# Attention value projection: fused high/low weight matmuls over one combined split-weight ring, full-bank accumulators, and scaling shared between ScalarE and VectorE

A Trainium2 kernel in raw Bass, reviewed for correctness before it was run.

## The reference

~~~python
import jax, jax.numpy as jnp
from jax import lax
import numpy as np
D_MODEL = 1024
BATCH = 1
SEQ = 256
DEPTH = 2
N_MIXERS = 2
N_HEADS = 16
HEAD_DIM = D_MODEL // N_HEADS
MOBA_BLOCK = 256
MOBA_TOPK = 3
Q_CHUNK = 128
POOL_WINDOWS = (2, 4, 8, 16)
N_POOL_GROUPS = len(POOL_WINDOWS)
POOL_GROUP_DIM = D_MODEL // N_POOL_GROUPS
D_FF = ((8 * D_MODEL // 3 + 127) // 128) * 128
N_ATTN_LAYERS = (DEPTH + N_MIXERS - 1) // N_MIXERS
N_POOL_LAYERS = DEPTH // N_MIXERS
EPS = 1e-6
NEG = -1e30
kernel_name = "hybrid_moba_pool_macaron"
def rmsnorm(x, g):
    xf = x.astype(jnp.float32)
    y = xf * lax.rsqrt(jnp.mean(xf * xf, axis=-1, keepdims=True) + EPS)
    return (y * g.astype(jnp.float32)).astype(x.dtype)
def swiglu(h, w_gate, w_up, w_down):
    return (jax.nn.silu(h @ w_gate) * (h @ w_up)) @ w_down
def alibi_slopes(n_heads):
    return jnp.exp2(-8.0 * jnp.arange(1, n_heads + 1, dtype=jnp.float32) / n_heads)
def moba_attention(h, w_qkv, w_o):
    B, S, D = h.shape
    H, dh, BS = N_HEADS, HEAD_DIM, MOBA_BLOCK
    qkv = h @ w_qkv
    q, k, v = jnp.split(qkv, 3, axis=-1)
    q = q.reshape(B, S, H, dh).astype(jnp.float32) * (dh ** -0.5)
    k = k.reshape(B, S, H, dh).astype(jnp.float32)
    v = v.reshape(B, S, H, dh).astype(jnp.float32)
    nb = -(-S // BS)
    pad = nb * BS - S
    k_pad = jnp.pad(k, ((0, 0), (0, pad), (0, 0), (0, 0)))
    v_pad = jnp.pad(v, ((0, 0), (0, pad), (0, 0), (0, 0)))
    k_blk = k_pad.reshape(B, nb, BS, H, dh).transpose(0, 3, 1, 2, 4)
    v_blk = v_pad.reshape(B, nb, BS, H, dh).transpose(0, 3, 1, 2, 4)
    k_mean = jnp.mean(k_blk, axis=3)
    slopes = alibi_slopes(H)
    n_sel = min(MOBA_TOPK, nb)
    b_ix = jnp.arange(B)[:, None, None, None]
    h_ix = jnp.arange(H)[None, None, :, None]
    def chunk(ci):
        t0 = ci * Q_CHUNK
        qc = lax.dynamic_slice_in_dim(q, t0, Q_CHUNK, axis=1)
        tpos = t0 + jnp.arange(Q_CHUNK, dtype=jnp.int32)
        j = t0 // BS
        gate = jnp.einsum('bchd,bhnd->bchn', qc, k_mean)
        gate = jnp.where(jnp.arange(nb) < j, gate, NEG)
        _, sel = lax.top_k(gate, n_sel)
        valid = jnp.arange(n_sel) < j
        kg = k_blk[b_ix, h_ix, sel]
        vg = v_blk[b_ix, h_ix, sel]
        kpos_sel = sel[..., None] * BS + jnp.arange(BS, dtype=jnp.int32)
        dist_sel = (tpos[None, :, None, None, None] - kpos_sel).astype(jnp.float32)
        s_sel = jnp.einsum('bchd,bchksd->bchks', qc, kg)
        s_sel = s_sel - slopes[None, None, :, None, None] * dist_sel
        s_sel = jnp.where(valid[None, None, None, :, None], s_sel, NEG)
        k_own = lax.dynamic_slice_in_dim(k_pad, j * BS, BS, axis=1)
        v_own = lax.dynamic_slice_in_dim(v_pad, j * BS, BS, axis=1)
        kpos_own = j * BS + jnp.arange(BS, dtype=jnp.int32)
        dist_own = tpos[:, None] - kpos_own[None, :]
        s_own = jnp.einsum('bchd,bshd->bchs', qc, k_own)
        s_own = s_own - slopes[None, None, :, None] * dist_own.astype(jnp.float32)[None, :, None, :]
        s_own = jnp.where((dist_own >= 0)[None, :, None, :], s_own, NEG)
        scores = jnp.concatenate([s_sel.reshape(B, Q_CHUNK, H, n_sel * BS), s_own], axis=-1)
        p = jax.nn.softmax(scores, axis=-1)
        p_sel = p[..., :n_sel * BS].reshape(B, Q_CHUNK, H, n_sel, BS)
        o = (jnp.einsum('bchks,bchksd->bchd', p_sel, vg)
             + jnp.einsum('bchs,bshd->bchd', p[..., n_sel * BS:], v_own))
        return o
    outs = lax.map(chunk, jnp.arange(S // Q_CHUNK, dtype=jnp.int32))
    o = outs.transpose(1, 0, 2, 3, 4).reshape(B, S, D).astype(h.dtype)
    return o @ w_o
def pool_mixer(h, w_pool, scale):
    B, S, D = h.shape
    G = POOL_GROUP_DIM
    hf = h.astype(jnp.float32)
    csum = jnp.concatenate([jnp.zeros((B, 1, D), jnp.float32), lax.cumsum(hf, axis=1)], axis=1)
    t = jnp.arange(S, dtype=jnp.int32)
    groups = []
    for g, w in enumerate(POOL_WINDOWS):
        c = csum[:, :, g * G:(g + 1) * G]
        lo = jnp.maximum(t + 1 - w, 0)
        win_sum = c[:, 1:] - c[:, lo]
        cnt = jnp.minimum(t + 1, w).astype(jnp.float32)
        groups.append(win_sum / cnt[None, :, None] - hf[:, :, g * G:(g + 1) * G])
    y = jnp.stack(groups, axis=2).astype(h.dtype)
    y = jnp.einsum('bsgc,gce->bsge', y, w_pool).reshape(B, S, D)
    return y * scale
def setup_inputs(seed: int = 0) -> dict:
    key = jax.random.key(seed)
    ks = jax.random.split(key, 11)
    f32 = jnp.float32
    x = jax.random.normal(ks[0], (BATCH, SEQ, D_MODEL), f32)
    ln_gains = 1.0 + 0.02 * jax.random.normal(ks[1], (DEPTH, 3, D_MODEL), f32)
    ffn_w_gate = jax.random.normal(ks[2], (DEPTH, 2, D_MODEL, D_FF), f32) * D_MODEL ** -0.5
    ffn_w_up = jax.random.normal(ks[3], (DEPTH, 2, D_MODEL, D_FF), f32) * D_MODEL ** -0.5
    ffn_w_down = jax.random.normal(ks[4], (DEPTH, 2, D_FF, D_MODEL), f32) * D_FF ** -0.5
    attn_w_qkv = jax.random.normal(ks[5], (N_ATTN_LAYERS, D_MODEL, 3 * D_MODEL), f32) * D_MODEL ** -0.5
    attn_w_o = jax.random.normal(ks[6], (N_ATTN_LAYERS, D_MODEL, D_MODEL), f32) * D_MODEL ** -0.5
    pool_w = jax.random.normal(ks[7], (N_POOL_LAYERS, N_POOL_GROUPS, POOL_GROUP_DIM, POOL_GROUP_DIM), f32) * POOL_GROUP_DIM ** -0.5
    pool_scale = 1.0 + 0.1 * jax.random.normal(ks[8], (N_POOL_LAYERS, D_MODEL), f32)
    final_gain = 1.0 + 0.02 * jax.random.normal(ks[9], (D_MODEL,), f32)
    return {"x": x, "ln_gains": ln_gains, "ffn_w_gate": ffn_w_gate, "ffn_w_up": ffn_w_up,
            "ffn_w_down": ffn_w_down, "attn_w_qkv": attn_w_qkv, "attn_w_o": attn_w_o,
            "pool_w": pool_w, "pool_scale": pool_scale, "final_gain": final_gain}
def reference(x, ln_gains, ffn_w_gate, ffn_w_up, ffn_w_down, attn_w_qkv, attn_w_o, pool_w, pool_scale, final_gain):
    for i in range(DEPTH):
        h = rmsnorm(x, ln_gains[i, 0])
        x = x + 0.5 * swiglu(h, ffn_w_gate[i, 0], ffn_w_up[i, 0], ffn_w_down[i, 0])
        h = rmsnorm(x, ln_gains[i, 1])
        m = i // N_MIXERS
        if i % N_MIXERS == 0:
            x = x + moba_attention(h, attn_w_qkv[m], attn_w_o[m])
        else:
            x = x + pool_mixer(h, pool_w[m], pool_scale[m])
        h = rmsnorm(x, ln_gains[i, 2])
        x = x + 0.5 * swiglu(h, ffn_w_gate[i, 1], ffn_w_up[i, 1], ffn_w_down[i, 1])
    return rmsnorm(x, final_gain)
_drawn_inputs = setup_inputs
def setup_inputs(seed=0):
    import zlib
    import numpy as np
    out = dict(_drawn_inputs(seed))
    spreads = {}
    factors = {}
    for name, (base, spread) in spreads.items():
        noise = np.random.default_rng([zlib.crc32(name.encode()), seed]).standard_normal(out[name].shape)
        drawn = base * np.exp(spread * noise) if base else spread * noise
        out[name] = __import__('jax').numpy.asarray(drawn.astype(out[name].dtype))
    for name, factor in factors.items():
        out[name] = (out[name] * factor).astype(out[name].dtype)
    return out
~~~

## The kernel before

This version passed the check below.

Parts that the change does not touch are left out, as marked.

~~~python
from contextlib import ExitStack
import concourse.bass as bass
from concourse import mybir
def build_trunk(nc, x_in, ln_gains, w_gate, w_up, w_down, w_qkv, w_o, pool_w, pool_scale, final_gain, out):
    f32 = mybir.dt.float32
    f32r = mybir.dt.float32r
    ALU = mybir.AluOpType
    ACT = mybir.ActivationFunctionType
    AX = mybir.AxisListType
    P = 128
    SEQ, D = x_in.shape[1], x_in.shape[2]
    F = w_gate.shape[3]
    DC = D // P
    FC = F // P
    TT = SEQ // P
    DB = DC // 2
    GW = 256
    GM = GW // P
    GROUPS = F // GW
    HD = 64
    HEADS = D // HD
    QH = GW // HD
    QUADS = HEADS // QH
    WINDOWS = (2, 4, 8, 16)
    NPG = len(WINDOWS)
    EPS = 1e-6
    NEG = -1e30
    ROWS = DC * GW
    RAW = 3
    FIRST = 3
    STEPS = ((0,), (1,), (2, 3), (4, 5), (6, 7))
    PAIRS = ((0, 1), (2, 3), (4, 5), (6, 7))
    SPL = 4
    EARLY = 6
    DOWN_CHUNKS = [min(DC, FC - c) for c in range(0, FC, DC)]
    OW = 512
    TK = ROWS // OW
    TOKEN_CHUNKS = [min(TK, FC - c) for c in range(0, FC, TK)]
    assert F % GW == 0 and SEQ == 2 * P and GM * D == ROWS and D == 2 * OW
    GU_TILES = 2 * GROUPS
    DOWN_TILES = DB * len(DOWN_CHUNKS)
    assert DOWN_TILES == 2 * len(TOKEN_CHUNKS)
    FFN_TILES = GU_TILES + DOWN_TILES
    ATT_TILES = 4 * QUADS
    COUNTS = 3 + 3 * NPG
    CONSTS = COUNTS + 1 + 5 + NPG * 3 * TT
# ... lines 47 to 50 left out
    TILES = FFN3 + FFN_TILES
    FFN_BASE = (FFN0, FFN1, FFN2, FFN3)
    FFN_NORM = (0, 2, 3, 5)
    NEXT_NORM = (1, 3, 4)
    FOLDS = (0, 1, 2, 3, 4, 5)
    FIRST_HALF = (0, 0, 1, 0)
    def gu_half(f, j):
        return 4 * ((j + FIRST_HALF[f]) % 2)
    def down_bank(f, d):
        return (gu_half(f, GROUPS) + d) % 8
    def first_pieces(n):
        return STEPS if n == 0 else PAIRS
    def step_of(k):
        return [s for s, ks in enumerate(STEPS) if k in ks][0]
    def step_tiles(s):
        return [(n, s if n == 0 else s - 1) for n in range(FIRST) if n == 0 or s]
    def stats_bank(norm):
        return {0: 7, 1: 4, 2: 7, 3: 3, 4: 4, 5: 7}[norm]
    ctx = ExitStack()
    with ctx:
        def sb(name, shape, dt=f32):
            return ctx.enter_context(nc.sbuf_tensor(name, shape, dt))
        def sem(name):
            return ctx.enter_context(nc.semaphore(name))
        raw = sb("raw", [P, RAW, ROWS])
        w_hi = sb("w_hi", [P, SPL, ROWS], f32r)
        w_lo = sb("w_lo", [P, SPL, ROWS], f32r)
        x = sb("x", [P, DC, SEQ])
        xg = sb("xg", [P, DC, 2, SEQ], f32r)
        xg_hi, xg_lo = xg[:, :, 0, :], xg[:, :, 1, :]
        h_all = sb("h_all", [P, FC, 2, SEQ], f32r)
        o_hi, o_lo = h_all[:, 0:DC, 0, :], h_all[:, 0:DC, 1, :]
        NORM_ROWS = 6 * DC
        gains_rows = sb("gains_rows", [NORM_ROWS, P])
        late_rows = sb("late_rows", [DC, P])
        gains = sb("gains", [P, 64])
        ident = sb("ident", [P, P])
        ones = sb("ones", [P, P])
        table = sb("table", [P, 2])
        sq_sum = sb("sq_sum", [P, SEQ])
        mean = sb("mean", [P, SEQ + TT])
        rms_sq = sb("rms_sq", [P, SEQ + TT])
        rstd = sb("rstd", [P, SEQ + TT])
        rstd_t = rstd[:, 0:SEQ]
        rstd_p = rstd[:, SEQ:SEQ + TT]
        half_rstd = sb("half_rstd", [P, SEQ])
        scratch = sb("scratch", [P, 4, GM * SEQ])
        g_sb, s_sb, u_sb, h_sb = [scratch[:, c, :].rearrange("p (m t) -> p m t", m=GM) for c in range(4)]
# ... lines 99 to 101 left out
        SC = 3 * P
# ... lines 103 to 117 left out
        psum = ctx.enter_context(nc.psum_tensor("psum", [P, 8, 2 * SEQ], f32))
# ... lines 119 to 131 left out
        ACT_COLS = 3 * P
# ... lines 133 to 169 left out
        x_T = sem("x_T")
        wo_pair = sem("wo_pair")
        pool_pair = sem("pool_pair")
        pooled = sem("pooled")
        pool_product = sem("pool_product")
        x_done = sem("x_done")
        xg_hi_done = sem("xg_hi_done")
        xg_lo_done = sem("xg_lo_done")
        sq_done = sem("sq_done")
        sq_added = sem("sq_added")
        sq_sum_done = sem("sq_sum_done")
        stats_done = sem("stats_done")
        inv_mean_done = sem("inv_mean_done")
        root_done = sem("root_done")
        newton = sem("newton")
        rstd_done = sem("rstd_done")
        half_rstd_done = sem("half_rstd_done")
        gains_T = sem("gains_T")
        gains_done = sem("gains_done")
        qkv_scaled = sem("qkv_scaled")
        first_v = sem("first_v")
        qk_corr = sem("qk_corr")
        qk_sum = sem("qk_sum")
        score_done = sem("score_done")
        score_biased = sem("score_biased")
        max_done = sem("max_done")
        exp_done = sem("exp_done")
        inv_done = sem("inv_done")
        prob_done = sem("prob_done")
        probT_done = sem("probT_done")
        probT_copied = sem("probT_copied")
        pv_done = sem("pv_done")
        o_hi_done = sem("o_hi_done")
        o_lo_done = sem("o_lo_done")
        inv_cnt_done = sem("inv_cnt_done")
        pool_u_scaled = [sem(f"pool_u_scaled{t}") for t in range(TT)]
        last_but_one_squared = sem("last_but_one_squared")
        last_but_one_added = sem("last_but_one_added")
        gain_loaded = sem("gain_loaded")
        token_sum = sem("token_sum")
        token_half = sem("token_half")
        x_tok_T = sem("x_tok_T")
        x_tok_copied = sem("x_tok_copied")
# ... lines 213 to 223 left out
        poolw_v = pool_w.rearrange("l g (m p) e -> l p g m e", p=P)
        def col_tile(ring, n):
            return ring[:, n % SPL, :].rearrange("p (k f) -> p k f", k=DC)
        def row_tile(ring, n):
# ... lines 228 to 232 left out
        def token_cols(ring, n, chunks):
            return ring[:, 0:chunks * OW].rearrange("p (s k f) -> p k s f", s=2, k=chunks)
        def tile_size(n):
            for f, n0 in enumerate(FFN_BASE):
                at = n - n0 - GU_TILES
                if 0 <= at < DOWN_TILES:
                    if f == 3:
                        return TOKEN_CHUNKS[at % len(TOKEN_CHUNKS)] * OW
                    return DOWN_CHUNKS[at % len(DOWN_CHUNKS)] * GW
            return ROWS
        def loads(n):
            return n // RAW + 1 + len([i for i in range(token_tile(0, 0), n + 1) if i % RAW == n % RAW])
        GAIN_COL = [0, DC, 2 * DC, 3 * DC, 4 * DC, 5 * DC]
        POOL_SCALE_COL = 6 * DC
        def gain(norm, d):
            return gains[:, GAIN_COL[norm] + d:GAIN_COL[norm] + d + 1]
        def head_bank(quad, hh):
            return (4, 5, 6, 7)[hh] if quad < QUADS - 1 else (1, 2, 0, 3)[hh]
        def o_bank(quad):
            return 3 if quad < QUADS - 1 else 1
        def v_acc(j, t):
            return psum[:, 0, t * GW:(t + 1) * GW] if j else psum[:, 6 + t, 0:GW]
        def qk_acc(s):
            return psum[:, 2 * s:2 * s + 2, :]
        def wait_y(eng, f, d):
            if d % 2 == 0:
                eng.wait_ge(y_done, DB * f + d // 2 + 1)
            else:
                eng.wait_ge(tile_used, down_tile(f, d // 2, len(DOWN_CHUNKS) - 1) + 1)
        def wait_pair(eng, norm, c):
            if norm == 2:
                if c < DB - 1:
                    eng.wait_ge(wo_pair, c + 1)
                else:
                    eng.wait_ge(tile_used, FFN1)
            else:
                if c < DB - 1:
                    eng.wait_ge(pool_pair, c + 1)
                else:
                    eng.wait_ge(pooled, 1)
        block = ctx.enter_context(nc.Block())
        @block.sync
        def _(sp):
# ... lines 276 to 342 left out
        def _(pool):
            built = [0]
            def step(ins):
                built[0] += 1
                ins.then_inc(consts_built, 1)
                pool.wait_ge(consts_built, built[0])
            step(pool.memset(ident[:, :], 0.0))
            step(pool.affine_select(out=ident[:, :], in_=ident[:, :], compare_op=ALU.not_equal, fill=1.0,
# ... lines 351 to 380 left out
        def _(pe):
# ... lines 382 to 410 left out
            def ffn(f):
# ... lines 412 to 473 left out
                def token_down_last():
# ... lines 475 to 478 left out
                    for s, out in enumerate((token_acc(1, 1)[:, 0:GW], last_share)):
                        if s == 1:
                            pe.wait_ge(x_tok_copied, 1)
                        for c in range(TOKEN_CHUNKS[part]):
# ... lines 483 to 485 left out
                            last = mm(out, h_all[:, k, 1, toks], hi[:, c, s, :], stop=(k == FC - 1))
                        last.then_inc(tile_used if s else token_half, 1)
                if f == 0:
                    for s in range(len(STEPS)):
# ... lines 490 to 543 left out
            def x_transposes(s):
# ... lines 545 to 551 left out
                last.then_inc(x_T, 1)
            pe.wait_ge(consts_built, 2)
            def idle_transposes(count):
                for _ in range(count):
# ... lines 556 to 563 left out
            idle_transposes(3)
            pe.wait_ge(consts_built, 3)
            pe.wait_ge(gains_done, 1)
            ffn(0)
            def column_product(n, banks, norm=None, stats_norm=None):
                hi, lo = col_tile(w_hi, n), col_tile(w_lo, n)
                for k in range(DC):
# ... lines 571 to 574 left out
                    last = split_products([(banks[m], hi[:, k, m * P:(m + 1) * P], lo[:, k, m * P:(m + 1) * P],
                                            xg[:, k], k == 0, k == DC - 1) for m in range(GM)])
                last.then_inc(tile_used, 1)
            def row_product(n, src_hi, src_lo, first=False, final=False, halfway=None):
                hi, lo = row_tile(w_hi, n), row_tile(w_lo, n)
                for d in range(DC):
                    if halfway and d == DC // 2:
                        halfway()
                    for m in range(GM):
                        cols = slice(d * P, (d + 1) * P)
                        last = passes(y_acc(d), hi[:, m, cols], lo[:, m, cols], src_hi[:, m, :], src_lo[:, m, :],
                                      start=(first and m == 0 and d % 2 == 0), stop=(final and m == GM - 1))
                    if final and d % 2 and d < DC - 1:
                        last.then_inc(wo_pair, 1)
                last.then_inc(tile_used, 1)
            def qkv_tile(j, s, norm=None, stats_norm=None):
                n = ATT0 + 3 * j + s
                weights(n)
                if s == 0:
                    if j:
                        pe.wait_ge(qkv_scaled, 3 * j)
                    else:
                        pe.wait_ge(x_done, DC + 6)
                elif s == 1:
                    if j > 1:
                        pe.wait_ge(o_lo_done, j - 1)
                elif j:
                    pe.wait_ge(qkv_scaled, 3 * j + 1)
                if s < 2:
                    column_product(n, (2 * s, 2 * s + 1), norm, stats_norm)
                    return
                hi, lo = col_tile(w_hi, n), col_tile(w_lo, n)
                for t in range(TT):
                    toks = slice(t * P, (t + 1) * P)
                    for k in range(DC):
                        out = v_acc(j, t)
                        mm(out, xg_hi[:, k, toks], hi[:, k, :], start=(k == 0))
                        mm(out, xg_hi[:, k, toks], lo[:, k, :])
                        last = mm(out, xg_lo[:, k, toks], hi[:, k, :], stop=(k == DC - 1))
                    if j == 0 and t == 0:
                        last.then_inc(first_v, 1)
                last.then_inc(tile_used, 1)
            def out_tile(j, halfway=None):
                n = ATT0 + 3 * QUADS + j
                weights(n)
                pe.wait_ge(o_lo_done, j + 1)
                chunks = slice(GM * j, GM * (j + 1))
                row_product(n, o_hi[:, chunks, :], o_lo[:, chunks, :], first=(j == 0), final=(j == QUADS - 1),
                            halfway=halfway)
            def head_rows(hh):
                return slice(HD * (hh % 2), HD * (hh % 2) + HD)
            def scores(j, half):
                heads = (2 * half, 2 * half + 1)
                if half == 0:
                    pe.wait_ge(qkv_scaled, 3 * j + 2)
                elif j == 0:
                    pe.wait_ge(qkv_scaled, 3)
                elif j == QUADS - 1:
                    pe.wait_ge(o_lo_done, j)
                    pe.wait_ge(qkv_scaled, 3 * QUADS)
                for hh in heads:
                    H = QH * j + hh
                    if H >= QH:
                        pe.wait_ge(probT_copied, H - QH + 1)
                for q, keys, cols in ((slice(0, P), slice(0, P), slice(0, P)),
                                      (slice(P, SEQ), slice(0, SEQ), slice(P, SC))):
                    for hh in heads:
                        last = mm(bank(head_bank(j, hh))[:, cols], q_sb[head_rows(hh), j % 2, half, q],
                                                k_sb[head_rows(hh), j % 2, half, keys], start=True, stop=True)
                last.then_inc(score_done, 2)
            def transposes(j, half):
                for hh in (2 * half, 2 * half + 1):
                    H = QH * j + hh
                    pe.wait_ge(prob_done, H + 1)
                    s = bank(head_bank(j, hh))
                    for b in range(3):
                        last = nc.tensor.transpose(s[:, b * P:(b + 1) * P], prob[:, hh, b * P:(b + 1) * P],
                                                   ident[:, :])
                    last.then_inc(probT_done, 1)
            def values(j, half):
                heads = (2 * half, 2 * half + 1)
                pe.wait_ge(probT_copied, QH * j + heads[1] + 1)
                if half == 0:
                    pe.wait_ge(qkv_scaled, 3 * (j + 1))
                    if j:
                        pe.wait_ge(o_lo_done, j)
                    if j < QUADS - 1:
                        pe.wait_ge(qkv_scaled, 3 * (j + 1) + 2)
                for t, toks, cols in ((0, slice(0, SEQ), slice(0, SEQ)), (1, slice(P, SEQ), slice(SEQ, SC))):
                    for hh in heads:
# ... lines 665 to 703 left out
            for g in range(NPG):
                pe.wait_ge(xg_lo_done, 4 * DC + GM * (g + 1))
                for t in range(TT):
                    toks = slice(t * P, (t + 1) * P)
                    for m in range(GM):
# ... lines 709 to 714 left out
                        last = mm(out, xg_lo[:, k, toks], whi[:, g, m, :], stop=(m == GM - 1))
                last.then_inc(pool_product if g < NPG - 1 else tile_used, 1)
            pe.wait_ge(inv_mean_done, 5)
            pe.wait_ge(consts_built, CONSTS)
            for d in range(DC):
                g, m = d // GM, d % GM
# ... lines 721 to 731 left out
        def _(act):
            def split_hi(n):
# ... lines 734 to 736 left out
                if n >= SPL:
                    act.wait_ge(tile_used, n - SPL + 1)
                size = tile_size(n)
                nc.scalar.activation(w_hi[:, n % SPL, 0:size], raw[:, n % RAW, 0:size], ACT.Copy).then_inc(hi_split, 1)
            def round_chunk(norm, d):
                if norm == 0:
                    act.wait_ge(x_T, step_of(d) + 1)
                    src = x_acc(d)
                else:
                    act.wait_ge(x_done, DC * norm + d + 1)
                    src = x[:, d, :]
                nc.scalar.activation(xg_hi[:, d, :], src, ACT.Copy, scale=gain(norm, d)).then_inc(xg_hi_done, 1)
            def square_x(norm, c):
                act.wait_ge(x_done, DC * norm + 2 * c + 2)
# ... lines 751 to 755 left out
            def copy_gate(f, j):
                act.wait_ge(tile_used, FFN_BASE[f] + 2 * j + 1)
                nc.scalar.activation(g_sb, corr_part(gu_half(f, j), GM), ACT.Copy).then_inc(gate_corr, 1)
            def gate_up(f):
                n0, g0 = FFN_BASE[f], f * GROUPS
                for j in range(GROUPS):
# ... lines 762 to 773 left out
                    act.wait_ge(h_done, g0 + j + 1)
                    nc.scalar.activation(h_all[:, GM * j:GM * (j + 1), 0, :], h_sb, ACT.Copy).then_inc(h_hi_done, 1)
            def load_root():
                nc.scalar.activation(table[:, 1:2], table[:, 0:1], ACT.Sqrt)
# ... lines 778 to 799 left out
            def token_down():
# ... lines 801 to 804 left out
                for t in range(TT):
                    act.wait_ge(x_tok_T, t + 1)
                    nc.scalar.activation(x_tok[:, t, :], psum[:, 2 * t:2 * t + 2, :].rearrange("p b c -> p (b c)"),
                                         ACT.Copy).then_inc(x_tok_copied, 1)
                for i in range(2, len(TOKEN_CHUNKS)):
                    split_hi(n + i + SPL)
                for o in range(2):
                    for t in range(TT):
# ... lines 813 to 827 left out
                        if o == 1:
                            root(6 + t, rstd_p[:, t:t + 1])
                            act.wait_ge(rstd_done, 7 + t)
                            act.wait_ge(out_gained, t + 1)
                            ours = out_cols(t, 0, ACT_COLS)
                            nc.scalar.activation(ours, ours, ACT.Copy,
                                                 scale=rstd_p[:, t:t + 1]).then_inc(out_scaled_act, 1)
                            act.wait_ge(out_scaled_act, t + 1)
                            act.wait_ge(out_scaled_dve, 2 * t + 2)
# ... lines 837 to 851 left out
            for s, chunks in enumerate(STEPS):
# ... lines 853 to 855 left out
                for n, i in step_tiles(s):
# ... lines 857 to 859 left out
                    nc.scalar.activation(w_hi[:, n, piece], raw[:, n, piece],
                                         ACT.Copy).then_inc(hi_split if final else first_hi[n], 1)
                    if n == 0 and s > 1:
                        for d in chunks:
# ... lines 864 to 867 left out
            for half in range(2):
# ... lines 869 to 873 left out
                nc.scalar.activation(w_hi[:, FIRST, part], raw[:, FIRST % RAW, part],
                                     ACT.Copy).then_inc(hi_split if half else half_hi, 1)
            copy_gate(0, 0)
            split_hi(SPL)
            root(0)
            gate_up(0)
            down(0)
            root(1, rstd)
            def exps(H):
                b, hh = H % 2, H % QH
                act.wait_ge(max_done, H + 1)
                nc.scalar.activation(prob[:, hh, 0:P], score[:, b, 0:P], ACT.Exp, bias=neg_max[:, b, 0:1],
                                     accum_out=row_sum[:, b, 0:1])
                nc.scalar.activation(prob[:, hh, P:SC], score[:, b, P:SC], ACT.Exp, bias=neg_max[:, b, 1:2],
                                     accum_out=row_sum[:, b, 1:2]).then_inc(exp_done, 1)
            def copy_probT(j, hh):
                H = QH * j + hh
                act.wait_ge(probT_done, H + 1)
                nc.scalar.activation(probT[:, hh, :], bank(head_bank(j, hh))[:, 0:SC],
                                     ACT.Copy).then_inc(probT_copied, 1)
            def copy_corrections(j, s):
                act.wait_ge(tile_used, ATT0 + 3 * j + s + 1)
                nc.scalar.activation((q_sb, k_sb)[s][:, j % 2], qk_acc(s)[:, :, SEQ:2 * SEQ],
                                     ACT.Copy).then_inc(qk_corr, 1)
            copy_corrections(0, 0)
            copy_corrections(0, 1)
            split_hi(ATT0 + SPL)
            split_hi(ATT0 + 1 + SPL)
            for j in range(QUADS):
                if j < QUADS - 1:
                    for hh in range(QH):
                        exps(QH * j + hh)
                    for s in range(2):
                        split_hi(ATT0 + 3 * j + 2 + s + SPL)
                        copy_corrections(j + 1, s)
                    for hh in range(QH):
                        copy_probT(j, hh)
                else:
                    for half in range(2):
                        heads = (2 * half, 2 * half + 1)
                        for hh in heads:
                            exps(QH * j + hh)
                        split_hi(ATT0 + 3 * j + 2 + half + SPL)
                        for hh in heads:
                            copy_probT(j, hh)
                split_hi(ATT0 + 3 * j + 4 + SPL)
                act.wait_ge(pv_done, QH * (j + 1))
                nc.scalar.activation(o_hi[:, GM * j:GM * (j + 1), :], acc_bank(o_bank(j)),
                                     ACT.Copy).then_inc(o_hi_done, 1)
            split_hi(ATT0 + ATT_TILES - 2 + SPL)
            mixer_boundary(2, FFN1)
            split_hi(ATT0 + ATT_TILES - 1 + SPL)
            root(2)
            gate_up(1)
            down(1)
            root(3)
            gate_up(2)
            down(2)
            root(4, rstd_p)
            act.wait_ge(rstd_done, 5)
            for g in range(NPG):
                if g < NPG // 2:
                    act.wait_ge(pool_product, NPG // 2)
                else:
                    act.wait_ge(tile_used, POOL0 + 1)
                nc.scalar.activation(pool_u[:, g, 0, :], pool_acc(g, 0), ACT.Copy,
                                     scale=rstd_p[:, 0:1]).then_inc(pool_u_scaled[0], 1)
            mixer_boundary(5, FFN3)
            split_hi(POOL0 - 1 + SPL)
# ... lines 943 to 948 left out
        def _(dve):
            def split_lo(n):
# ... lines 951 to 954 left out
                nc.vector.tensor_tensor(w_lo[:, n % SPL, 0:size], raw[:, n % RAW, 0:size],
                                        w_hi[:, n % SPL, 0:size].bitcast(f32), ALU.subtract).then_inc(lo_split, 1)
            def rest_chunk(norm, d):
                dve.wait_ge(xg_hi_done, norm * DC + (d if norm else STEPS[step_of(d)][-1]) + 1)
# ... lines 959 to 964 left out
                nc.vector.scalar_tensor_tensor(out=xg_lo[:, d, :], in0=src, scalar=gain(norm, d),
                                               in1=xg_hi[:, d, :].bitcast(f32),
                                               op0=ALU.mult, op1=ALU.subtract).then_inc(xg_lo_done, 1)
            def add_squares(norm, c):
                dve.wait_ge(sq_done, norm * DB + c + 1)
                if c > 1:
                    dve.wait_ge(sq_added, FOLDS.index(norm) * (DB - 1) + c - 1)
                nc.vector.tensor_tensor(sq[:, 0:2, :], sq[:, 0:2, :], sq[:, 2 * c:2 * c + 2, :],
                                        ALU.add).then_inc(sq_added, 1)
            def fold_squares(norm):
                dve.wait_ge(sq_added, (FOLDS.index(norm) + 1) * (DB - 1))
                nc.vector.tensor_tensor(sq_sum[:, :], sq[:, 0, :], sq[:, 1, :], ALU.add).then_inc(sq_sum_done, 1)
            steps = [0]
            def newton_step(ins):
                steps[0] += 1
                ins.then_inc(newton, 1)
                dve.wait_ge(newton, steps[0])
            def inverse_mean(norm, cols=slice(0, SEQ), between=None):
                dve.wait_ge(stats_done, norm + 1)
                newton_step(nc.vector.tensor_scalar(mean[:, cols], psum[:, stats_bank(norm), cols], 1.0 / D, EPS,
# ... lines 985 to 988 left out
            def refine_rstd(norm, cols=slice(0, SEQ)):
# ... lines 990 to 994 left out
                nc.vector.scalar_tensor_tensor(out=r, in0=rr, scalar=1.5, in1=r,
                                               op0=ALU.add, op1=ALU.mult).then_inc(rstd_done, 1)
                dve.wait_ge(rstd_done, norm + 1)
            rstd_m = rstd_t.unsqueeze(1).broadcast_to([P, GM, SEQ])
            half_rstd_m = half_rstd[:, :].unsqueeze(1).broadcast_to([P, GM, SEQ])
            def add_gate(f, j):
                dve.wait_ge(gate_corr, f * GROUPS + j + 1)
                nc.vector.tensor_tensor(g_sb, main_part(gu_half(f, j), GM), g_sb, ALU.add).then_inc(gate_sum, 1)
            def gate_up(f):
                n0, g0 = FFN_BASE[f], f * GROUPS
                nc.vector.tensor_scalar(half_rstd[:, :], rstd_t, 0.5, None, ALU.mult).then_inc(half_rstd_done, 1)
                for j in range(GROUPS):
                    b = gu_half(f, j)
                    if f or j:
                        add_gate(f, j)
                    dve.wait_ge(gate_sum, g0 + j + 1)
                    nc.vector.tensor_tensor(g_sb, g_sb, rstd_m, ALU.mult).then_inc(gate_scaled, 1)
                    split_lo(n0 + 2 * j + SPL if f or j else SPL + 1)
                    dve.wait_ge(up_corr, g0 + j + 1)
                    nc.vector.tensor_tensor(u_sb, main_part(b + GM, GM), u_sb, ALU.add).then_inc(up_sum, 1)
                    dve.wait_ge(up_sum, g0 + j + 1)
                    dve.wait_ge(half_rstd_done, f + 1)
                    nc.vector.tensor_tensor(u_sb, u_sb, half_rstd_m, ALU.mult).then_inc(up_scaled, 1)
                    dve.wait_ge(up_scaled, g0 + j + 1)
                    dve.wait_ge(silu_done, g0 + j + 1)
                    nc.vector.tensor_tensor(h_sb, s_sb, u_sb, ALU.mult).then_inc(h_done, 1)
                    if f or j:
                        split_lo(n0 + 2 * j + 1 + SPL)
# ... lines 1023 to 1026 left out
            def add_y(f, d):
                both = psum[:, down_bank(f, d), :]
                wait_y(dve, f, d)
                nc.vector.tensor_tensor(x[:, d, :], both[:, SEQ:2 * SEQ], x[:, d, :], ALU.add).then_inc(y_sum, 1)
                dve.wait_ge(y_sum, DC * f + d + 1)
                nc.vector.tensor_tensor(x[:, d, :], both[:, 0:SEQ], x[:, d, :], ALU.add).then_inc(x_done, 1)
            def down(f):
                norm = NEXT_NORM[f]
# ... lines 1035 to 1085 left out
            def apply_gain(t, at, width):
                nc.vector.scalar_tensor_tensor(out=out_cols(t, at, at + width), in0=x_tok[:, t, at:at + width],
                                               scalar=D ** 0.5, in1=gain_row[:, at:at + width], op0=ALU.mult,
                                               op1=ALU.mult).then_inc(out_gained, 1)
            def token_rstd(t):
                dve.wait_ge(token_squared, TT + t + 1)
# ... lines 1092 to 1094 left out
                if t == TT - 1:
                    dve.wait_ge(token_squared, 2 * TT + 1)
                    newton_step(nc.vector.tensor_tensor(m, m, token_sums[:, t, 2:3], ALU.add))
                nc.vector.reciprocal(rstd_p[:, t:t + 1], m).then_inc(inv_mean_done, 1)
                if t == TT - 1:
                    apply_gain(t, OW + GW, GW)
                refine_rstd(6 + t, slice(SEQ + t, SEQ + t + 1))
            def token_down():
# ... lines 1103 to 1109 left out
                for t in range(TT):
                    add_token_sums(1, t)
                    token_rstd(t)
                    for ours in (out_cols(t, OW, D), out_cols(t, ACT_COLS, OW)):
                        nc.vector.tensor_scalar(ours, ours, rstd_p[:, t:t + 1], None,
                                                ALU.mult).then_inc(out_scaled_dve, 1)
            def split_lo_ahead(n, half):
                dve.wait_ge(hi_split, n + 1)
                part = slice(half * ROWS // 2, (half + 1) * ROWS // 2)
                nc.vector.tensor_tensor(w_lo[:, n % SPL, part], raw[:, n % RAW, part], w_hi[:, n % SPL, part].bitcast(f32),
                                        ALU.subtract).then_inc(lo_split if half else up_half, 1)
            def mixer_boundary(norm, scalar, per_chunk=False, split_ahead=None):
                for c in range(DB + 1):
                    if c < DB:
# ... lines 1124 to 1131 left out
                        else:
                            ins = nc.vector.scalar_tensor_tensor(out=xs, in0=pair, scalar=scalar, in1=xs,
                                                                 op0=ALU.mult, op1=ALU.add)
                        ins.then_inc(x_done, 2)
                    if c:
                        rest_chunk(norm, 2 * c - 2)
# ... lines 1138 to 1143 left out
            dve.wait_ge(gains_T, 1)
            nc.vector.tensor_copy(gains[:, 0:NORM_ROWS], psum[:, 0, 0:NORM_ROWS]).then_inc(gains_done, 1)
            dve.wait_ge(gains_done, 1)
            for s, chunks in enumerate(STEPS):
# ... lines 1148 to 1180 left out
            dve.wait_ge(late_T, 1)
            nc.vector.tensor_copy(gains[:, NORM_ROWS:NORM_ROWS + DC], psum[:, stats_bank(0), SEQ:SEQ + DC]).then_inc(gains_done, 1)
            inverse_mean(0, between=lambda: split_lo_half(1))
            add_gate(0, 0)
            split_lo(SPL)
            refine_rstd(0)
            gate_up(0)
            dve.wait_ge(consts_built, COUNTS)
            nc.vector.reciprocal(count[:, :, :], count[:, :, :]).then_inc(inv_cnt_done, 1)
            down(0)
            inverse_mean(1, slice(0, SEQ + TT))
            refine_rstd(1, slice(0, SEQ + TT))
            def qkv_scale(j, s):
                if s < 2:
                    done = 2 * j + s + 1
                    qk = (q_sb, k_sb)[s][:, j % 2]
                    dve.wait_ge(qk_corr, done)
                    nc.vector.tensor_tensor(qk, qk_acc(s)[:, :, 0:SEQ], qk, ALU.add).then_inc(qk_sum, 1)
                    dve.wait_ge(qk_sum, done)
                if s == 0:
                    ins = nc.vector.scalar_tensor_tensor(out=qk, in0=qk, scalar=HD ** -0.5, in1=rstd_m,
                                                         op0=ALU.mult, op1=ALU.mult)
                elif s == 1:
                    ins = nc.vector.tensor_tensor(qk, qk, rstd_m, ALU.mult)
                else:
                    for t in range(TT):
                        if j == 0 and t == 0:
                            dve.wait_ge(first_v, 1)
                        else:
                            dve.wait_ge(tile_used, ATT0 + 3 * j + s + 1)
                        ins = nc.vector.tensor_scalar(v_sb[:, j % 2, t, :], v_acc(j, t),
                                                      rstd_p[:, t:t + 1], None, ALU.mult)
                ins.then_inc(qkv_scaled, 1)
            def bias_and_max(j, hh):
                H = QH * j + hh
                b = H % 2
                slope = 2.0 ** (-8.0 * (H + 1) / HEADS)
                dve.wait_ge(score_done, H + 1)
                nc.vector.scalar_tensor_tensor(out=score[:, b, :], in0=dist[:, :], scalar=-slope,
                                               in1=bank(head_bank(j, hh))[:, 0:SC], op0=ALU.mult,
                                               op1=ALU.add).then_inc(score_biased, 1)
                dve.wait_ge(score_biased, H + 1)
                nc.vector.tensor_reduce(neg_max[:, b, 0:1], score[:, b, 0:P], AX.X, ALU.max, negate=True)
                nc.vector.tensor_reduce(neg_max[:, b, 1:2], score[:, b, P:SC], AX.X, ALU.max,
                                        negate=True).then_inc(max_done, 1)
            def normalise(H):
                b, hh = H % 2, H % QH
                dve.wait_ge(exp_done, H + 1)
                nc.vector.reciprocal(row_inv[:, b, :], row_sum[:, b, :]).then_inc(inv_done, 1)
                dve.wait_ge(inv_done, H + 1)
                nc.vector.tensor_scalar(prob[:, hh, 0:P], prob[:, hh, 0:P], row_inv[:, b, 0:1], None, ALU.mult)
                nc.vector.tensor_scalar(prob[:, hh, P:SC], prob[:, hh, P:SC], row_inv[:, b, 1:2], None,
                                        ALU.mult).then_inc(prob_done, 1)
            dve.wait_ge(consts_built, CONSTS)
            qkv_scale(0, 0)
            qkv_scale(0, 1)
# ... lines 1237 to 1286 left out
            for g in range(NPG):
# ... lines 1288 to 1291 left out
                else:
                    dve.wait_ge(tile_used, POOL0 + 1)
                nc.vector.tensor_scalar(pool_u[:, g, 1, :], pool_acc(g, 1), rstd_p[:, 1:2], None,
                                        ALU.mult).then_inc(pool_u_scaled[1], 1)
            dve.wait_ge(gains_done, 2)
            mixer_boundary(5, lambda d: gains[:, POOL_SCALE_COL + d:POOL_SCALE_COL + d + 1], per_chunk=True,
# ... lines 1298 to 1304 left out
_INS = ["x", "ln_gains", "ffn_w_gate", "ffn_w_up", "ffn_w_down", "attn_w_qkv", "attn_w_o", "pool_w", "pool_scale",
        "final_gain"]
def kernel(**inputs):
# ... lines 1308 to 1312 left out
    for name in _INS:
        a = np.ascontiguousarray(inputs[name])
        arrays[f"in_{name}_dram"] = a
        args.append(nc.dram_tensor(f"in_{name}_dram", a.shape, mybir.dt.from_np(a.dtype), kind="ExternalInput").ap())
    shape = inputs["x"].shape
    out = nc.dram_tensor("out_dram", shape, mybir.dt.float32, kind="ExternalOutput").ap()
# ... lines 1319 to 1322 left out
~~~

## The change

The value projection used three 256-column matmuls per contraction chunk. The change keeps the high and low weight parts in one tensor, so a single 512-column matmul of `xg_hi` yields the main product and one correction, and a second 256-column matmul adds the other correction. Each token half now fills a whole PSUM bank, so the accumulators move to banks 6/7, 0/1 or 4/5 depending on the quad. ScalarE scales the correction half into `v_sb`, and VectorE then adds the scaled main half.

~~~diff
--- before.py
+++ after.py
@@ -72,10 +72,10 @@
             return ctx.enter_context(nc.sbuf_tensor(name, shape, dt))
         def sem(name):
             return ctx.enter_context(nc.semaphore(name))
         raw = sb("raw", [P, RAW, ROWS])
-        w_hi = sb("w_hi", [P, SPL, ROWS], f32r)
-        w_lo = sb("w_lo", [P, SPL, ROWS], f32r)
+        w_parts = sb("w_parts", [P, 2, SPL, ROWS], f32r)
+        w_hi, w_lo = w_parts[:, 0], w_parts[:, 1]
         x = sb("x", [P, DC, SEQ])
         xg = sb("xg", [P, DC, 2, SEQ], f32r)
         xg_hi, xg_lo = xg[:, :, 0, :], xg[:, :, 1, :]
         h_all = sb("h_all", [P, FC, 2, SEQ], f32r)
@@ -187,8 +187,9 @@
         gains_T = sem("gains_T")
         gains_done = sem("gains_done")
         qkv_scaled = sem("qkv_scaled")
         first_v = sem("first_v")
+        v_corr = sem("v_corr")
         qk_corr = sem("qk_corr")
         qk_sum = sem("qk_sum")
         score_done = sem("score_done")
         score_biased = sem("score_biased")
@@ -250,9 +251,10 @@
             return (4, 5, 6, 7)[hh] if quad < QUADS - 1 else (1, 2, 0, 3)[hh]
         def o_bank(quad):
             return 3 if quad < QUADS - 1 else 1
         def v_acc(j, t):
-            return psum[:, 0, t * GW:(t + 1) * GW] if j else psum[:, 6 + t, 0:GW]
+            first_bank = 6 if j == 0 else 4 if j == QUADS - 1 else 0
+            return psum[:, first_bank + t, :]
         def qk_acc(s):
             return psum[:, 2 * s:2 * s + 2, :]
         def wait_y(eng, f, d):
             if d % 2 == 0:
@@ -597,27 +599,33 @@
                         pe.wait_ge(x_done, DC + 6)
                 elif s == 1:
                     if j > 1:
                         pe.wait_ge(o_lo_done, j - 1)
-                elif j:
+                elif 0 < j < QUADS - 1:
                     pe.wait_ge(qkv_scaled, 3 * j + 1)
                 if s < 2:
                     column_product(n, (2 * s, 2 * s + 1), norm, stats_norm)
                     return
-                hi, lo = col_tile(w_hi, n), col_tile(w_lo, n)
+                hi = col_tile(w_hi, n)
+                both = w_parts[:, :, n % SPL, :].rearrange("p s (k f) -> p s k f", k=DC)
                 for t in range(TT):
                     toks = slice(t * P, (t + 1) * P)
-                    for k in range(DC):
-                        out = v_acc(j, t)
-                        mm(out, xg_hi[:, k, toks], hi[:, k, :], start=(k == 0))
-                        mm(out, xg_hi[:, k, toks], lo[:, k, :])
-                        last = mm(out, xg_lo[:, k, toks], hi[:, k, :], stop=(k == DC - 1))
+                    if j == QUADS - 1:
+                        pe.wait_ge(probT_copied, QH * (j - 1) + t + 1)
+                    for k0 in range(0, DC, 2):
+                        for k in (k0, k0 + 1):
+                            mm(v_acc(j, t).rearrange("p (s f) -> p s f", s=2), xg_hi[:, k, toks], both[:, :, k, :],
+                               start=(k == 0))
+                        for k in (k0, k0 + 1):
+                            last = mm(v_acc(j, t)[:, GW:2 * GW], xg_lo[:, k, toks], hi[:, k, :], stop=(k == DC - 1))
                     if j == 0 and t == 0:
                         last.then_inc(first_v, 1)
                 last.then_inc(tile_used, 1)
             def out_tile(j, halfway=None):
                 n = ATT0 + 3 * QUADS + j
                 weights(n)
+                if j == 0:
+                    pe.wait_ge(qkv_scaled, 3 * QUADS)
                 pe.wait_ge(o_lo_done, j + 1)
                 chunks = slice(GM * j, GM * (j + 1))
                 row_product(n, o_hi[:, chunks, :], o_lo[:, chunks, :], first=(j == 0), final=(j == QUADS - 1),
                             halfway=halfway)
@@ -630,9 +638,8 @@
                 elif j == 0:
                     pe.wait_ge(qkv_scaled, 3)
                 elif j == QUADS - 1:
                     pe.wait_ge(o_lo_done, j)
-                    pe.wait_ge(qkv_scaled, 3 * QUADS)
                 for hh in heads:
                     H = QH * j + hh
                     if H >= QH:
                         pe.wait_ge(probT_copied, H - QH + 1)
@@ -894,11 +901,22 @@
             def copy_corrections(j, s):
                 act.wait_ge(tile_used, ATT0 + 3 * j + s + 1)
                 nc.scalar.activation((q_sb, k_sb)[s][:, j % 2], qk_acc(s)[:, :, SEQ:2 * SEQ],
                                      ACT.Copy).then_inc(qk_corr, 1)
+            def scale_v_corrections(j):
+                act.wait_ge(consts_built, CONSTS)
+                act.wait_ge(rstd_done, 2)
+                for t in range(TT):
+                    if j == 0 and t == 0:
+                        act.wait_ge(first_v, 1)
+                    else:
+                        act.wait_ge(tile_used, ATT0 + 3 * j + 3)
+                    nc.scalar.activation(v_sb[:, j % 2, t, :], v_acc(j, t)[:, GW:2 * GW], ACT.Copy,
+                                         scale=rstd_p[:, t:t + 1]).then_inc(v_corr, 1)
             copy_corrections(0, 0)
             copy_corrections(0, 1)
             split_hi(ATT0 + SPL)
+            scale_v_corrections(0)
             split_hi(ATT0 + 1 + SPL)
             for j in range(QUADS):
                 if j < QUADS - 1:
                     for hh in range(QH):
@@ -915,8 +933,10 @@
                             exps(QH * j + hh)
                         split_hi(ATT0 + 3 * j + 2 + half + SPL)
                         for hh in heads:
                             copy_probT(j, hh)
+                if j < QUADS - 1:
+                    scale_v_corrections(j + 1)
                 split_hi(ATT0 + 3 * j + 4 + SPL)
                 act.wait_ge(pv_done, QH * (j + 1))
                 nc.scalar.activation(o_hi[:, GM * j:GM * (j + 1), :], acc_bank(o_bank(j)),
                                      ACT.Copy).then_inc(o_hi_done, 1)
@@ -1203,14 +1223,12 @@
                 elif s == 1:
                     ins = nc.vector.tensor_tensor(qk, qk, rstd_m, ALU.mult)
                 else:
                     for t in range(TT):
-                        if j == 0 and t == 0:
-                            dve.wait_ge(first_v, 1)
-                        else:
-                            dve.wait_ge(tile_used, ATT0 + 3 * j + s + 1)
-                        ins = nc.vector.tensor_scalar(v_sb[:, j % 2, t, :], v_acc(j, t),
-                                                      rstd_p[:, t:t + 1], None, ALU.mult)
+                        dve.wait_ge(v_corr, TT * j + t + 1)
+                        ins = nc.vector.scalar_tensor_tensor(out=v_sb[:, j % 2, t, :], in0=v_acc(j, t)[:, 0:GW],
+                                                             scalar=rstd_p[:, t:t + 1], in1=v_sb[:, j % 2, t, :],
+                                                             op0=ALU.mult, op1=ALU.add)
                 ins.then_inc(qkv_scaled, 1)
             def bias_and_max(j, hh):
                 H = QH * j + hh
                 b = H % 2
~~~

## The check

The check is the build for the chip, then a run in the instruction-level simulator with its race detector on. The run must end, and the outputs must be finite and agree with the reference within bounds. The ways it can end:

A. it passes
B. a data race: two accesses to the same memory (SBUF, PSUM or DRAM) that nothing orders, a PSUM bank conflict among them
C. a semaphore race: a wait that different increments can meet, or an increment or clear that is not ordered with a wait and can change what the wait sees
D. deadlock or hang: instructions wait on each other for ever, whether the build finds the cycle, the simulator stops, or the run times out
E. NaN or inf turns up in an output or on the way
F. wrong values: finite, but they differ from the reference by more than the check allows
G. a read of memory that was never written or still holds another tile's data, or an access out of bounds
H. the build refuses the kernel: no space, an operand or instruction that the hardware rules do not allow, or a check of the builder such as low-precision accumulation
I. the chip stops the program with an error

## The review, before the run

Constants: DC = 8, TT = 2, QH = 4, QUADS = 4, SPL = 4.

**Product.** `both[:, :, k, :]` is [128, 2, 256] with an 8192-element step between parts, which fits a 16-bit step. The output is 512 fp32, exactly one bank. `start=(k == 0)` opens the whole bank. Every `xg_lo` product for `k` follows the wide product for that `k`, so it adds to columns already written. Main is hi·hi; the correction is hi·lo + lo·hi. The algebra is unchanged.

**Weight ring.** `w_hi` and `w_lo` become views with the old shapes and the same total space. `weights(n)` still precedes the tile. The last matmul still raises `tile_used` once, after the last read of both parts.

**V banks, quad 0 (6, 7).** FFN 0 down uses bank (4+d)%8, so banks 6 and 7 are d = 2, 3. The q tile's `x_done, DC + 6` covers d = 0..5, and `add_y` read both halves. `scores(0, 1)` waits `qkv_scaled` 3 before it overwrites them.

**Quads 1, 2 (0, 1).** Bank 1 is newly used. The wait `qkv_scaled, 3 * j + 1` follows the q sum, which read both banks after ScalarE's correction copy. The next q tile waits `3 * j`, meaning V is scaled.

**Quad 3 (4, 5).** These are quad 2's head banks. `QH * (j - 1) + t + 1` gives 9 and 10, the copies of heads 8 (bank 4) and 9 (bank 5). Scores of quad 3 use banks 1, 2, 0, 3, so dropping the 12 wait there is sound: bank 0 is free at `qkv_scaled` 11, and bank 3 by `o_lo_done` 3. `out_tile(0)` gains the wait for 12, which protects banks 4/5 if the output accumulators are in 4..7, as the remaining layout implies.

**Concurrent readers.** VectorE touches half t only after `v_corr` 2j+t+1, when ScalarE has left that bank. ScalarE then reads the other bank. For quad 0, ScalarE may read bank 6 while TensorE writes bank 7.

**`v_sb`.** Slot (j+1)%2 was last read by `values(j-1)`. ScalarE already waited `pv_done` 4j in the previous trip. TensorE reads only after `qkv_scaled` 3(j+1), which covers both writers. `rstd_p` is covered by `rstd_done` 2, and `consts_built` is also awaited. `v_corr` has one producer, two increments per quad.

**Hang.** ScalarE's new wait for V(j+1) sits after `copy_probT(j)` and before `o_hi(j)`. V(j+1) does not itself wait for the output of quad j. The old wait for 12 in `scores(3, 1)` shows V(3) is issued before it, so no cycle runs through `o_lo_done` 3. The weights of V(j+1), tile ATT0+3j+5, are hi-split before ScalarE's trip j. VectorE now waits for ScalarE, which needs all four of quad j's transposes. That is safe if the four `normalise` calls precede `qkv_scale(j+1, 2)`. ScalarE's order supports this, since all `exps` of quad j precede the corrections of quad j+1.

**Least trust.** The TensorE schedule is not shown. If `qkv_tile(3, 2)` came before `transposes(2, 0)`, its wait for `probT_copied` 9 would never be met. V previously waited for scaled q, and `values` waits for copied probabilities and scaled k. Both fit q, k, transposes, V, values.

**Operands.** VectorE takes one PSUM input and one SBUF input, all starting in one quadrant. A per-partition scale on a ScalarE Copy is already used for `pool_u`. The in-place add is elementwise. `v_sb`'s declaration is not shown; q and k are read the same way without a bitcast.

**Numerics.** Scaling the halves before adding costs about one fp32 rounding.

Chances: A 82%, B 5%, C 1%, D 6%, E 1%, F 2%, G 1%, H 2%, I 0%.

Forecast: A

## The result

The version passed the check. It also gave the right result on a Trainium2 chip.

## An earlier try

An earlier version of this change failed with a data race:

~~~text
RaceCondition: Single-core race (core 0)
WRITE(v_sb) without proper synchronization with prior op READ(v_sb) which is Pool instruction #30, but this WRITE is only synchronized with Pool instructions through #20.
Prior Instruction I-449 :  PL TensorScalarAffineSelect wait:S[consts_built]>=24 out=[dt.float32@band_set+256:[[2048, 128], [1, 256]]] in=[R[Pool_zero], dt.float32@v_sb_set:[[1024, 128], [1, 256]]] base=-128 pattern=[[1, 256]] channel_multiplier=-1 compare_op=AluOpType.is_ge fill_value=nan  update:S[consts_built]++1
Current Instruction I-6215 : ACT Activation wait:S[first_v]>=1 out=[dt.float32@v_sb_set:[[1024, 128], [1, 256]]] in=[dt.float32@psum_set+3328:[[4096, 128], [1, 256]], 0, dt.float32@rstd_set+256:[[258, 128], [1, 1]], 0] func=ActivationFunctionType.Copy  update:S[v_corr]++1
  F
~~~

From that version to this one:

~~~diff
--- before.py
+++ after.py
@@ -246,19 +246,20 @@
         GAIN_COL = [0, DC, 2 * DC, 3 * DC, 4 * DC, 5 * DC]
         POOL_SCALE_COL = 6 * DC
         def gain(norm, d):
             return gains[:, GAIN_COL[norm] + d:GAIN_COL[norm] + d + 1]
         def head_bank(quad, hh):
             return (4, 5, 6, 7)[hh] if quad < QUADS - 1 else (1, 2, 0, 3)[hh]
         def o_bank(quad):
             return 3 if quad < QUADS - 1 else 1
         def v_acc(j, t):
-            return psum[:, (0 if j else 6) + t, :]
+            first_bank = 6 if j == 0 else 4 if j == QUADS - 1 else 0
+            return psum[:, first_bank + t, :]
         def qk_acc(s):
             return psum[:, 2 * s:2 * s + 2, :]
         def wait_y(eng, f, d):
             if d % 2 == 0:
                 eng.wait_ge(y_done, DB * f + d // 2 + 1)
             else:
                 eng.wait_ge(tile_used, down_tile(f, d // 2, len(DOWN_CHUNKS) - 1) + 1)
         def wait_pair(eng, norm, c):
             if norm == 2:
@@ -593,54 +594,57 @@
                 weights(n)
                 if s == 0:
                     if j:
                         pe.wait_ge(qkv_scaled, 3 * j)
                     else:
                         pe.wait_ge(x_done, DC + 6)
                 elif s == 1:
                     if j > 1:
                         pe.wait_ge(o_lo_done, j - 1)
-                elif j:
+                elif 0 < j < QUADS - 1:
                     pe.wait_ge(qkv_scaled, 3 * j + 1)
                 if s < 2:
                     column_product(n, (2 * s, 2 * s + 1), norm, stats_norm)
                     return
                 hi = col_tile(w_hi, n)
                 both = w_parts[:, :, n % SPL, :].rearrange("p s (k f) -> p s k f", k=DC)
                 for t in range(TT):
                     toks = slice(t * P, (t + 1) * P)
+                    if j == QUADS - 1:
+                        pe.wait_ge(probT_copied, QH * (j - 1) + t + 1)
                     for k0 in range(0, DC, 2):
                         for k in (k0, k0 + 1):
                             mm(v_acc(j, t).rearrange("p (s f) -> p s f", s=2), xg_hi[:, k, toks], both[:, :, k, :],
                                start=(k == 0))
                         for k in (k0, k0 + 1):
                             last = mm(v_acc(j, t)[:, GW:2 * GW], xg_lo[:, k, toks], hi[:, k, :], stop=(k == DC - 1))
                     if j == 0 and t == 0:
                         last.then_inc(first_v, 1)
                 last.then_inc(tile_used, 1)
             def out_tile(j, halfway=None):
                 n = ATT0 + 3 * QUADS + j
                 weights(n)
+                if j == 0:
+                    pe.wait_ge(qkv_scaled, 3 * QUADS)
                 pe.wait_ge(o_lo_done, j + 1)
                 chunks = slice(GM * j, GM * (j + 1))
                 row_product(n, o_hi[:, chunks, :], o_lo[:, chunks, :], first=(j == 0), final=(j == QUADS - 1),
                             halfway=halfway)
             def head_rows(hh):
                 return slice(HD * (hh % 2), HD * (hh % 2) + HD)
             def scores(j, half):
                 heads = (2 * half, 2 * half + 1)
                 if half == 0:
                     pe.wait_ge(qkv_scaled, 3 * j + 2)
                 elif j == 0:
                     pe.wait_ge(qkv_scaled, 3)
                 elif j == QUADS - 1:
                     pe.wait_ge(o_lo_done, j)
-                    pe.wait_ge(qkv_scaled, 3 * QUADS)
                 for hh in heads:
                     H = QH * j + hh
                     if H >= QH:
                         pe.wait_ge(probT_copied, H - QH + 1)
                 for q, keys, cols in ((slice(0, P), slice(0, P), slice(0, P)),
                                       (slice(P, SEQ), slice(0, SEQ), slice(P, SC))):
                     for hh in heads:
                         last = mm(bank(head_bank(j, hh))[:, cols], q_sb[head_rows(hh), j % 2, half, q],
                                                 k_sb[head_rows(hh), j % 2, half, keys], start=True, stop=True)
@@ -893,18 +897,19 @@
                 H = QH * j + hh
                 act.wait_ge(probT_done, H + 1)
                 nc.scalar.activation(probT[:, hh, :], bank(head_bank(j, hh))[:, 0:SC],
                                      ACT.Copy).then_inc(probT_copied, 1)
             def copy_corrections(j, s):
                 act.wait_ge(tile_used, ATT0 + 3 * j + s + 1)
                 nc.scalar.activation((q_sb, k_sb)[s][:, j % 2], qk_acc(s)[:, :, SEQ:2 * SEQ],
                                      ACT.Copy).then_inc(qk_corr, 1)
             def scale_v_corrections(j):
+                act.wait_ge(consts_built, CONSTS)
                 act.wait_ge(rstd_done, 2)
                 for t in range(TT):
                     if j == 0 and t == 0:
                         act.wait_ge(first_v, 1)
                     else:
                         act.wait_ge(tile_used, ATT0 + 3 * j + 3)
                     nc.scalar.activation(v_sb[:, j % 2, t, :], v_acc(j, t)[:, GW:2 * GW], ACT.Copy,
                                          scale=rstd_p[:, t:t + 1]).then_inc(v_corr, 1)
             copy_corrections(0, 0)
~~~

## Which parts matter

Each of these was run through the same check:

- the change without its part at lines 601 to 613 (from `elif j:`) of the kernel before: was refused by the build ("AssertionError: matmul output free dimension mismatch: expected 256 (rhs free dimension), but got 512 /   line 382, in build_trunk: @block.tensor /   line 675, in _: qkv_tile(0, 2)")

## Why

**First write to `v_sb`.** The earlier try decides this one. The race detector named an ACT Activation writing `v_sb_set` against Pool instruction #30, a `TensorScalarAffineSelect` that reads the same 256 columns while constants are built. The ACT operand sits at PSUM offset 3328 = 6 × 512 + 256. That is the correction half of bank 6, so quad 0, `t = 0`, and the wait printed is `S[first_v]>=1`.

Before the change the only attention writer of `v_sb` was VectorE, which stood behind `dve.wait_ge(consts_built, CONSTS)` just above `qkv_scale(0, 0)`. The change puts a ScalarE write in front of VectorE's, so VectorE's wait no longer protects the buffer. `first_v` covers the matmul and `rstd_done` covers the scale. Neither covered the Pool read, because ScalarE was synchronised only through Pool #20. `act.wait_ge(consts_built, CONSTS)` closes the hole: CONSTS is 45, and the Pool instruction waits for 24 and adds one.

**Later writes to `v_sb`.** `scale_v_corrections(j + 1)` reuses the slot that `values(j - 1)` read. ScalarE has already passed `act.wait_ge(pv_done, QH * (j + 1))` in the trip before, with value 4j. VectorE's in-place add waits `v_corr` at `TT * j + t + 1`. One producer increments it twice per quad.

**Accumulation inside a bank.** The wide matmul with `start=(k == 0)` opens all 512 columns. Every narrow matmul for a given `k` comes after the wide one for that `k`. The Trainium skill (PSUM — Partial Sum Buffer) says a starting matmul clears the written-bits of the whole bank. A start at each `k0` would therefore drop the earlier partial sums and give wrong values (not run).

**Banks of quad 3.** V now lands in banks 4 and 5. The waits for `probT_copied` 9 and 10 show that heads 8 and 9, which held those banks, have been copied out. Quad 3's scores use banks 1, 2, 0 and 3, so they no longer meet V. The wait for `qkv_scaled` 12 moved to `out_tile(0)`, whose accumulator banks are not printed.

In the earlier try V of quad 3 sat in banks 0 and 1. Head 12 also used bank 1, and `scores(3, 0)` waited for `qkv_scaled` 11, which does not cover V of quad 3, and for `probT_copied` 9 and 10. No line printed orders those two uses. The run stopped at the `v_sb` race, so whether this would have failed is not shown.

**No cycle.** On ScalarE, trip 2 runs the four `copy_probT` calls first and `scale_v_corrections(3)` after them. On TensorE, V of quad 3 waits for `probT_copied` 9 and then raises `tile_used`. With the two ScalarE calls exchanged, ScalarE would wait for V, and V would wait for copies that come later in ScalarE's own order: a deadlock (not run).

**The part left out.** Without the part in `qkv_tile` the build refuses a 512-column output for a 256-column operand. This shows that the wider `v_acc` and the wide matmul belong together. It says nothing about ordering.

**Not settled.** Between the earlier try and this version the `consts_built` wait and the bank moves changed together. No run separates them, and none that got past the build removes the `probT_copied` wait or the moved wait for 12. The order of TensorE's calls and the banks of `y_acc` are not printed.

## On a chip

Little is left open, because this version also gave the right result on a Trainium2 chip. The standing risk is two engines in one PSUM bank at the same time, which the Trainium skill (PSUM — Partial Sum Buffer) says raises an error and can return wrong data. In the code VectorE reads a half of V only after `v_corr` shows that ScalarE has finished reading that half's bank.

## The review in hindsight

The forecast was right. The deciding steps were the bank-by-bank accounts with numbers: `probT_copied` 9 and 10 for banks 4 and 5, `qkv_scaled` 11 for bank 0, `o_lo_done` 3 for bank 3, and `v_corr` gating VectorE. The hang argument, from ScalarE's order of `copy_probT` before the V corrections, also held.

There is one real gap. The review says "`consts_built` is also awaited" in passing and names `values(j-1)` as the last reader of the slot. It gives no reason for the wait. The earlier try, which lacked this line, failed with the data race that the line closes, since Pool reads `v_sb` during the constants build.

The Pool instruction that reads `v_sb` is in lines left out, so that reader could not be seen. The hint that could be seen was `dve.wait_ge(consts_built, CONSTS)` just before `qkv_scale(0, 0)`. It stood in front of the old first writer, so the new first writer needed the same guarantee.

The place named for least trust, the order of V against the transposes of quad 2, did not fail. Naming it was reasonable, since that order is not printed.

## What to carry to other kernels

When the first write to a buffer moves to another engine, list every wait the old writer stood behind, including those outside the function that writes, and give the new writer each one that protects the buffer. A buffer may serve as scratch in a setup phase, so its last reader can be an engine that the main phase never mentions. When an accumulator widens or moves to other banks, write down the previous and the next occupant of each bank and the wait between them.
